# A change to a kernel

A Trainium2 kernel in raw Bass. Each change is traced through the code before it is run; then its result is given, and at the end why.

## The inputs

From the reference program:

~~~python
D_MODEL = 2048
BATCH = 1
SEQ = 256
DEPTH = 1
CHUNK = 64
Q_BLOCK = 128
N_BRANCH = 3
D_RNN = D_MODEL // 2
N_RNN_BLOCKS = 8
RNN_BLOCK = D_RNN // N_RNN_BLOCKS
CONV_WIDTH = 4
LRU_C = 8.0
N_HEADS = 8
HEAD_DIM = 128
D_ATTN = N_HEADS * HEAD_DIM
D_POOL = D_MODEL // 2
POOL_WINDOWS = (2, 4, 8, 16)
N_POOL_GROUPS = 4
POOL_GROUP = D_POOL // N_POOL_GROUPS
D_FF = ((-(-8 * D_MODEL // 3) + 255) // 256) * 256
NORM_EPS = 1e-6
IN_SIZES = (D_RNN, D_RNN, D_ATTN, D_ATTN, D_ATTN, N_HEADS, D_POOL, N_BRANCH * D_MODEL)
D_IN = D_RNN * 2 + D_ATTN * 3 + N_HEADS + D_POOL + N_BRANCH * D_MODEL
MIX_DIM = D_MODEL
RWKV_HEAD = 64
RWKV_DIM = MIX_DIM // 2
RWKV_HEADS = RWKV_DIM // RWKV_HEAD
RWKV_DECAY_LORA = max(32, int(round(1.8 * RWKV_DIM ** 0.5 / 32)) * 32)
RWKV_AAA_LORA = max(32, int(round(1.8 * RWKV_DIM ** 0.5 / 32)) * 32)
RWKV_MV_LORA = max(32, int(round(0.6 * RWKV_DIM ** 0.5 / 32)) * 32)
RWKV_GN_EPS = RWKV_HEAD * 1e-5
RWKV_L2_EPS = 1e-12
GDN_HEAD = 128
def setup_inputs(seed=0):
    out = dict(first_inputs(seed))
    for name, value in second_inputs(seed + 1).items():
        if name != "x":
            out[name + "_2"] = value
    return out
def setup_inputs(seed=0):
    import zlib
    import numpy as np
    out = dict(_drawn_inputs(seed))
    spreads = {}
    factors = {'b_rg': 37.67,
     'b_ig': 23.467,
     'rwkv_w_up_2': 8.0,
     'rwkv_a0_2': 3.591,
     'rwkv_k_k_2': 11.164,
     'rwkv_k_a_2': 2.701,
     'rwkv_r_k_2': 3.451,
     'rwkv_ln_w_2': 2.86,
     'rwkv_ln_b_2': 8.0,
     'gdn_norm_w_2': 3.067}
    for name, (base, spread) in spreads.items():
        noise = np.random.default_rng([zlib.crc32(name.encode()), seed]).standard_normal(out[name].shape)
        drawn = base * np.exp(spread * noise) if base else spread * noise
        out[name] = __import__('jax').numpy.asarray(drawn.astype(out[name].dtype))
    for name, factor in factors.items():
        out[name] = (out[name] * factor).astype(out[name].dtype)
    return out
~~~

## The kernel

This version passes the check below. Parts that the changes do not touch are left out, as marked.

~~~python
from contextlib import ExitStack
import concourse.bass as bass
from concourse import mybir
F32 = mybir.dt.float32
F32R = mybir.dt.float32r
ALU = mybir.AluOpType
ACT = mybir.ActivationFunctionType
AX_X = mybir.AxisListType.X
P = 128
T = 256
D = 2048
KT = D // P
NT = 8
H = 8
# ... lines 15 to 18 left out
KB = 1024
# ... lines 20 to 24 left out
        self.strips, self.bodies, self.sources = strips, bodies, sources
        ring, hi = self.ring, self.hi
        self.per = sum(n for n, _ in strips)
        self.base = before.base + before.per * before.bodies if before else 0
# ... lines 29 to 33 left out
        at = 0
# ... lines 35 to 47 left out
def build(nc, a, out):
    ctx = ExitStack()
    with ctx:
        base = -(-nc.sbuf_base // 64) * 64
        RING, XO, HHO, HLO, HO = base, base + 48 * KB, base + 64 * KB, base + 80 * KB, base + 96 * KB
        WO = base + 112 * KB
        CO = WO + 80 * KB
        used = {}
        def at(name, shape, off, dt=F32):
            return nc.alloc_sbuf_tensor_at(name, shape, dt, offset=off)
        const_at = [CO]
        def const(name, shape, dt=F32):
            n = 4
            for s in shape[1:]:
                n *= s
            t = at(name, shape, const_at[0], dt)
            const_at[0] += -(-n // 32) * 32
            assert const_at[0] <= nc.sbuf_usable_end, name
            return t
# ... lines 67 to 69 left out
        def bank(b):
            return psum[:, b, :]
# ... lines 72 to 82 left out
        U = {0: at("u_in", [P, KT, T], HO), 1: at("u_ffn", [P, KT, T], WO + 32 * KB)}
# ... lines 84 to 91 left out
        TO = WO + 48 * KB
# ... lines 93 to 101 left out
        gated_sum = at("gated_sum", [P, 2, CN], TO + 24 * KB)
        Fh = at("ffn_hi", [P, FT, T], HO, F32R)
        Fl = at("ffn_lo", [P, FT, T], HO + FT * KB, F32R)
# ... lines 105 to 113 stand in the diff
        ssq = const("sum_squares", [P, 2, 4])
        ssq2 = const("sum_squares_gained", [P, 2, 4])
        rcol, rcol1 = const("rstd_col", [P, 2]), const("rstd_col_final1", [P, 2])
        lam8 = const("lam8", [P, NT])
# ... lines 118 to 130 stand in the diff
        w_rg = at("w_rg_s", [P, NT, P], WO + 24 * KB)
# ... lines 132 to 138 stand in the diff
        groups = [[("g_mix", 16), ("conv_w", 32), ("conv_b", 8), ("b_rg", 8), ("b_ig", 8), ("lru_lambda", 8),
# ... lines 140 to 144 left out
        for g in groups:
            spans.append((ncols, sum(k for _, k in g)))
            for n, k in g:
                col[n] = ncols
# ... lines 149 to 157 stand in the diff
                                                     chunk_masks[:, 7, :], chunk_masks[:, 8, :])
# ... lines 159 to 164 stand in the diff
        CH = 64
# ... lines 166 to 182 left out
        kk, rw_tmp, bonus = slot("kk", HO), slot("rw_scratch", HO + 8 * KB), slot("bonus", HHO + 8 * KB)
# ... lines 184 to 196 left out
        y_rw = Vw
# ... lines 198 to 204 stand in the diff
        GU = (16, 64)
        x_gc, xt_gc = slot("gd_x_chunks", TO + 4 * KB, GU), slot("gd_xt_chunks", R2, GU)
# ... lines 207 to 212 left out
        o_g, o_sq = slot("gd_o", HO + 8 * KB), slot("gd_o_sq", TO)
# ... lines 214 to 219 left out
        def bc(m, n):
            return m[:].unsqueeze(1).to_broadcast([P, n, P])
# ... lines 222 to 235 stand in the diff
# ... lines 236 to 238 left out
        def step(name):
            e, k = step_of[name]
            made[e] += 1
            assert made[e] == k, name
            return step_sem[e]
        def at_step(name):
            e, k = step_of[name]
            return step_sem[e], k
        sems = {}
        def S(name):
            if name not in sems:
                sems[name] = sem(name)
            return sems[name]
# ... lines 252 to 254 left out
        par_landed = sem("params_landed")
# ... lines 256 to 263 left out
        ffn_silu, ffn_up, ffn_turned, rows_read, col_ready = (
# ... lines 265 to 267 left out
        mw_landed, mix_tables = sem("mixer_weights_landed"), sem("mixer_tables_built")
# ... lines 269 to 274 left out
        f_rows = sem("f_rows")
# ... lines 276 to 334 left out
            def settle(ins):
                n[0] += 1
                ins.then_inc(chain[name], 1)
                e.wait_ge(chain[name], n[0])
            return settle
        def loops(e, g, body, last=None):
# ... lines 341 to 349 left out
        def _(sp):
# ... lines 351 to 356 left out
            for g, tile in zip(groups, rows):
                r = 0
                for n, k in g:
# ... lines 360 to 365 left out
                    elif n == "rwkv_mu_2":
                        sp.dma_start(tile[r + 26:r + 27, 0:32], src[26 * P:3360].rearrange("(r c) -> r c", r=1)).then_inc(par_landed, 16)
                        sp.dma_start(tile[r:r + 26, :], src[0:26 * P].rearrange("(r c) -> r c", c=P)).then_inc(par_landed, 16)
# ... lines 369 to 372 left out
                    sp.dma_start(tile[r:r + k, :], src).then_inc(par_landed, 16)
# ... lines 374 to 380 stand in the diff
            def load(g, i, j0=0, j1=None):
                for j, src in list(enumerate(g.sources(i)))[j0:j1]:
                    wait(sp, chunks_used, g.chunk(i, j) - g.ring + 1)
                    sp.dma_start(raw[j % g.ring][:], src).then_inc(landed[j % g.ring], 16)
            def loads(g, last=None):
                loops(sp, g, lambda i: load(g, i), last)
            load(in1, 0, j0=4)
# ... lines 388 to 394 stand in the diff
# ... lines 395 to 398 left out
            sp.dma_start(gain_row[:], a["g_final"].unsqueeze(0).to_broadcast([P, D])).then_inc(gain_landed, 16)
# ... lines 400 to 439 left out
        def _(gp):
# ... lines 441 to 446 stand in the diff
                             pattern=[[-1, P]], channel_multiplier=1).then_inc(consts, 1)
            gp.affine_select(out=causal[:], in_=causal[:], compare_op=ALU.is_ge, fill=NEG, base=0,
                             pattern=[[-1, P]], channel_multiplier=1).then_inc(consts, 1)
# ... lines 450 to 452 left out
            for g, w in enumerate((2, 4, 8, 16)):
                for t in range(w - 1):
                    last = gp.memset(recip_cnt[:, g, t:t + 1], 1.0 / (t + 1))
            last.then_inc(mix_tables, 1)
# ... lines 457 to 473 stand in the diff
# ... lines 474 to 491 left out
            gp.wait_ge(chunks_used, dn1.end)
# ... lines 493 to 498 stand in the diff
            gp.wait_ge(S("rw_gram"), 20)
            gp.memset(state[:], 0.0).then_inc(S("rw_state"), 1)
            for half in range(2):
                hs = slice(4 * half, 4 * half + 4)
                for o, g, base, cm in ((0, x_g, -1, 1), (1, aqk, 0, -1)):
                    v = g[:].rearrange("p (c h) n -> p c h n", c=2)[:, :, hs, :]
                    gp.wait_ge(S("gd_gam"), 2 * half + o + 1)
                    gp.affine_select(out=v, in_=v, compare_op=ALU.is_ge, fill=0.0, base=base, pattern=[[0, 2], [0, 4], [-cm, P]],
                                     channel_multiplier=cm).then_inc(S("gd_gam_masked"), 1)
# ... lines 508 to 511 left out
        def _(pe):
# ... lines 513 to 520 left out
            tr(bank(0)[:, 0:KT], g_rows[:], ident[0:KT, 0:KT]).then_inc(g_turned, 1)
            def first_turn(q):
                pe.wait_ge(x_piece[q], 16)
                wait(pe, n_u, q - 1)
# ... lines 525 to 531 stand in the diff
# ... lines 532 to 677 left out
# ... lines 678 to 684 stand in the diff
# ... lines 685 to 730 left out
# ... lines 731 to 736 stand in the diff
                wait(pe, sc_exp, h - 1)
                s = bank(4 + h % 2)
                for t in range(2):
# ... lines 740 to 747 stand in the diff
# ... lines 748 to 808 left out
            def sums_of_heads(o, cols, src):
# ... lines 810 to 818 stand in the diff
                for n in range(n0, n1):
                    last = mm(bank(b0 + (n - n0) // 2)[:, (n % 2) * T:(n % 2 + 1) * T], m[:], src[:, n, :], start=(n % 2 == 0),
                              stop=True, skip_group_check=True)
                return last
            def token_scalars():
                pe.wait_ge(*at_step("g_out"))
                pe.wait_ge(*at_step("gd_cum"))
                pe.wait_ge(*at_step("gd_beta"))
                once = ident[0:2 * H, 0:2 * H].rearrange("p (h r) -> p h r", r=2)[:, :, 0]
                for c in range(2):
                    tk = slice(c * P, (c + 1) * P)
# ... lines 830 to 833 left out
            def in2_body(i):
                j = 0
                for s in range(2):
                    wait(pe, strips_out, in2.strip(i, s) - 1)
                    for c in range(4):
# ... lines 839 to 857 left out
                        if i == 3 and j == 0:
# ... lines 859 to 868 stand in the diff
                            head_sums(rw_tmp, 4, head_ones).then_inc(step("rk_sum"), 1)
# ... lines 870 to 881 stand in the diff
                tk = slice(cp * P, (cp + 1) * P)
# ... lines 883 to 939 left out
            for k in range(5):
# ... lines 941 to 947 left out
# ... lines 948 to 954 stand in the diff
                        tk = slice(c * P, (c + 1) * P)
# ... lines 956 to 1047 left out
            for k in range(5):
# ... lines 1049 to 1054 left out
                elif k == 2:
# ... lines 1056 to 1062 stand in the diff
                        tk = slice(c * P, (c + 1) * P)
# ... lines 1064 to 1071 left out
                    turn_v(0)
# ... lines 1073 to 1089 stand in the diff
                pe.wait_ge(S("gd_x_out"), 10 + b + 1)
# ... lines 1091 to 1127 left out
            def outputs():
                pe.wait_ge(S("gd_vn"), 1)
                for h in range(H):
# ... lines 1131 to 1134 left out
                    last = mm(b[:, o + P:o + T], v_new[:, h, :], aqk[:, 8 + h, :], start=False, stop=True, skip_group_check=True)
# ... lines 1136 to 1146 stand in the diff
# ... lines 1147 to 1149 left out
        def _(act):
# ... lines 1151 to 1387 left out
            A(gb[:], row_sums[:], ACT.Exp).then_inc(step("gd_eg_rows"), 1)
            act.wait_ge(*at_step("kk"))
            A(rw_tmp[:], kk[:], ACT.Square).then_inc(step("kk_sq"), 1)
# ... lines 1391 to 1395 left out
# ... lines 1396 to 1402 stand in the diff
            A(kk[:], cum[:], ACT.Exp).then_inc(step("e_plus"), 1)
# ... lines 1404 to 1410 left out
# ... lines 1411 to 1417 stand in the diff
# ... lines 1418 to 1420 left out
            for cp in range(2):
                for m, dst in enumerate((at_tok, bt_tok)):
                    act.wait_ge(S("rw_tok"), 4 * cp + m + 1)
                    A(dst[:, cp, :], psum[:, 2 * m:2 * m + 2, :].rearrange("p b n -> p (b n)"), ACT.Copy).then_inc(S("rw_ab_tok_out"), 1)
# ... lines 1425 to 1479 left out
            for m in range(4):
# ... lines 1481 to 1487 stand in the diff
# ... lines 1488 to 1491 left out
            act.wait_ge(S("gd_xt_made"), 1)
# ... lines 1493 to 1503 left out
            for b in range(4):
# ... lines 1505 to 1511 stand in the diff
# ... lines 1512 to 1526 left out
        def _(dve):
# ... lines 1528 to 1586 left out
            def softplus_series(tmp, w2, res):
                settle(V.tensor_scalar(res, w2, 1.0 / 17, None, ALU.mult))
                for m in range(15, 1, -2):
                    settle(V.scalar_tensor_tensor(res, res, 1.0 / m, w2, ALU.add, ALU.mult))
                settle(V.scalar_tensor_tensor(res, res, 1.0, tmp, ALU.add, ALU.mult))
# ... lines 1592 to 1597 left out
            def softplus_end(z, tmp, res):
                settle(V.tensor_scalar(tmp, z, 0.0, None, ALU.max))
                settle(V.scalar_tensor_tensor(res, res, 2.0, tmp, ALU.mult, ALU.add))
            def softplus(n, z, e, tmp, w2, res, meanwhile=None):
# ... lines 1602 to 1604 left out
# ... lines 1605 to 1610 stand in the diff
                    V.tensor_tensor(dst[:, bass.ds(i * 8 + s * 4, 4), :], pair(s % 2), rstds(), ALU.mult).then_inc(strips_out, 1)
# ... lines 1612 to 1634 left out
            def pool_level(w, src, dst, n0):
                V.tensor_tensor(dst[:, n0:, w:], src[:, n0:, w:], src[:, n0:, 0:T - w], ALU.add)
                settle(V.tensor_copy(dst[:, n0:, 0:w], src[:, n0:, 0:w]))
            pin = proj[:, 5 * NT:6 * NT, :]
# ... lines 1639 to 1647 stand in the diff
            V.scalar_tensor_tensor(spt[1][:], spt[0][:], -1.0, spt[0][:], ALU.mult, ALU.max).then_inc(sp_abs, 1)
            V.memset(ones8[:], 1.0)
            chunks(in1, 0, 6, 7)
            softplus_argument(0, spt[1][:], spt[2][:], spt[3][:])
            softplus_series(spt[2][:], spt[3][:], lam8[:])
            chunks(in1, 0, 7, 8)
# ... lines 1654 to 1660 stand in the diff
# ... lines 1661 to 1730 left out
            V.tensor_tensor(t1b[:], t1b[:], ry, ALU.mult).then_inc(step("rnn_out"), 1)
# ... lines 1732 to 1740 stand in the diff
            V.tensor_tensor(yl[0][:], t1b[:], yh[0][:].bitcast(F32), ALU.subtract).then_inc(y_ready, 1)
# ... lines 1742 to 1752 stand in the diff
# ... lines 1753 to 1949 left out
            V.tensor_scalar(gn[0][:], row_sums[:], dtb[:], None, ALU.add).then_inc(step("ab_out"), 1)
            V.tensor_copy(lp[:, 0:2, :], bank(6).rearrange("p (k n) -> p k n", k=2))
            V.tensor_copy(lp[0:32, 2, :], bank(7)[0:32, 0:T]).then_inc(step("lora_out"), 1)
# ... lines 1953 to 1978 left out
            shifted(0).then_inc(step("r_shifted"), 1)
            chunks(in2, 2, 3, 4)
            dve.wait_ge(*at_step("gd_expA"))
# ... lines 1982 to 1990 stand in the diff
# ... lines 1991 to 1993 left out
            dve.wait_ge(*at_step("reset_built"))
# ... lines 1995 to 2001 left out
            V.tensor_tensor(ld[:], cum[:], ld[:], ALU.subtract).then_inc(step("l_prev"), 1)
# ... lines 2003 to 2008 left out
# ... lines 2009 to 2015 stand in the diff
            for n in range(NT):
                last = V.tensor_scalar(rw_tmp[:, n, :], a_lr[:, n, :], -1.0, pcol("rwkv_k_a_2", n), ALU.add, ALU.mult)
            settle(last)
# ... lines 2019 to 2025 stand in the diff
            for n in range(NT):
                last = V.scalar_tensor_tensor(rw_tmp[:, n, :], Rw[:, n, :], pcol("rwkv_r_k_2", n), Kw[:, n, :], ALU.mult, ALU.mult)
            last.then_inc(step("rk"), 1)
            chunks(in2, 3, 7, 8)
            dve.wait_ge(*at_step("kk_bc"))
            V.tensor_tensor(v4(kk[:]), psum[:, 4:8, :], v4(kk[:]), ALU.mult).then_inc(step("kk_out"), 1)
# ... lines 2032 to 2071 left out
            chunks(in2, 5, 5, 6)
# ... lines 2073 to 2082 stand in the diff
            dve.wait_ge(*at_step("gd_silu_v"))
            f(5, 0)
            f(5, 1)
            V.tensor_copy(Rt, kk[:]).then_inc(step("rw_fm"), 1)
            dve.wait_ge(*at_step("l2_bc"))
# ... lines 2088 to 2206 left out
# ... lines 2207 to 2217 stand in the diff
            normed(1)
# ... lines 2219 to 2221 left out
                last = V.tensor_tensor(q_g[:, h, :], cv[:, h // 2, P:T], bank(2 + h // 4)[:, (h % 4) * P:(h % 4 + 1) * P], ALU.mult)
# ... lines 2223 to 2229 stand in the diff
                V.tensor_copy(z_low[64:P, u, :].rearrange("p u n -> p (u n)"), bank(b)[64:P, :]).then_inc(S("gd_z_low_out"), 1)
# ... lines 2231 to 2248 left out
            V.tensor_tensor(v_new[:].rearrange("p k n -> p (k n)"), u_g[:, 8:16, :].rearrange("p k n -> p (k n)"),
                            psum[:, 2:4, :].rearrange("p b n -> p (b n)"), ALU.subtract).then_inc(S("gd_vn"), 1)
            chunks(wo2, 0, 1, 2)
            zz = proj2[:, 40:48, :]
            for b in range(4):
                dve.wait_ge(S("gd_o_sq"), b + 1)
                n = slice(2 * b, 2 * b + 2)
                last = V.scalar_tensor_tensor(o_g[:, n, :].rearrange("p k n -> p (k n)"), bank(b), pcol("gdn_norm_w_2"),
# ... lines 2257 to 2265 stand in the diff
                V.tensor_tensor(v4(yfin[:, 8 + 4 * q:12 + 4 * q, :]), v4(o_g[:, 4 * q:4 * q + 4, :]), psum[:, 6:8, :],
                                ALU.mult).then_inc(y2_made, 1)
            for q in range(2):
                dve.wait_ge(y2_hi, 2 + q)
                k = slice(8 + 4 * q, 12 + 4 * q)
                V.tensor_tensor(Ml[1][:, k, :], yfin[:, k, :], Mh[:, k, :].bitcast(F32), ALU.subtract).then_inc(y2_parts, 1)
# ... lines 2272 to 2314 left out
~~~

## The check

Each version is built for the chip and then run in the instruction-level simulator with its race detector on. The run must end, and the outputs must be finite and agree with the reference within bounds. A version can fail by a data race, a semaphore race, a deadlock, NaN or inf, wrong values, a read of memory that it has not written, or a refusal by the build. The simulator fills memory that was never written with NaN and refuses most reads of bytes that still belong to an earlier tile. The race detector takes semaphore waits and drains, with what follows from them, as order. Queue order serves between TensorE's matmuls and transposes, except in the row-tile case below; on another engine it does not order a compute instruction's write after an earlier compute instruction's read, whatever the distance. It also counts as data races, when nothing orders them, two engines on one PSUM bank and 32-partition quadrant, reads included; two matmuls from different row tiles of one tiling mode into one bank and quadrant; and two Pool instructions in which different Q7 cores both read or both write the same 16 partitions, the cores being counted from each operand's start partition. A wait on an engine's compute instruction covers its earlier compute instructions. Most reads of SBUF or PSUM bytes last written under another tensor's name are refused, padding included.

## Change 1, to the kernel above

~~~diff
--- before.py
+++ after.py
@@ -105,9 +105,11 @@
         act_gate = at("ffn_act", [P, 2, CN], HO + 2 * FT * KB)
         act_up = at("ffn_act_up", [P, 2, CN], HO + 2 * FT * KB + 4 * KB)
         ident = const("ident", [P, P])
+        pair_at = const_at[0]
         ones = const("ones", [P, P])
         causal_at = const_at[0]
-        causal = const("causal", [P, P])
+        causal, causal_r = const("causal", [P, P]), at("causal_r", [P, P], causal_at, F32R)
+        low_rows = const("low_rows", [64, 1])
         par1 = const("par1", [P, 316])
         rstd_at = const_at[0]
         rstd = const("rstd", [P, T])
@@ -118,13 +120,16 @@
         g_first = const("g_mix_col", [P, KT])
         g_rows = at("g_mix_rows", [KT, P], WO + 75 * KB)
         spt = [const(f"sp_tmp{n}", [P, NT]) for n in range(4)]
-        fT = [at(f"f_tmp{n}", [2 * H, T], TO + KB * n) for n in range(4)]
+        fT = [at(f"f_tmp{n}", [4 * H, T], TO + KB * n) for n in range(4)]
         ones_at = const_at[0]
-        ones8 = const("ones_rows", [2 * H, T])
+        ones8 = const("ones_rows", [4 * H, T])
+        row_sums_at = const_at[0]
         row_sums = const("row_sums", [2 * H, T])
-        bfor = const("b_forget_col", [2 * H, 1])
+        f_sums = at("forget_sums", [4 * H, T], row_sums_at)
+        bfor = const("b_forget_col", [4 * H, 1])
         wf_at = const_at[0]
         wf = const("w_forget", [P, KT, H])
+        ident_r = const("ident_r", [P, P], F32R)
         neg_max = const("neg_max", [P, 4])
         rowsum = const("rowsum", [P, 4])
         rows = [at(f"param_rows{n}", [P, P], WO + 76 * KB + 512 * n) for n in range(3)]
@@ -132,7 +137,7 @@
         w_ig = at("w_ig_s", [P, NT, P], WO + 28 * KB)
         w_pl = at("w_pool_s", [P, 4, 2, 256], WO + 32 * KB)
         recip_cnt = at("recip_cnt", [P, 4, T], WO + 16 * KB)
-        wf2 = at("w_forget_twice", [P, KT, 2 * H], TO)
+        wf2 = at("w_forget_rows", [P, KT, 4 * H], TO)
         probs = at("probs", [P, 2, 384], TO)
         probsT = at("probs_t", [P, 2, 384], TO + 3 * KB)
         vtok = at("v_tokens", [P, 2, 1024], HO + 8 * KB)
@@ -149,9 +154,11 @@
                 ncols += k
         def pcol(name, k=0, rows=P):
             return par1[0:rows, col[name] + k:col[name] + k + 1]
-        sel = const("head_rows", [2 * H, 8 * P])
-        hsel, hsel_pair = at("head_cols", [P, NT, 2 * H], wf_at), at("head_cols_pair", [P, NT, 2 * H], causal_at)
-        head_rstd = at("head_rstd", [2 * H, T], rstd_at)
+        sel_at = const_at[0]
+        sel = const("head_rows", [64, 8 * P])
+        sel_r = at("head_rows_r", [64, 8 * P], sel_at, F32R)
+        hsel, hsel_pair = at("head_cols", [P, NT, 4 * H], wf_at), at("head_cols_pair", [P, NT, 4 * H], pair_at)
+        head_rstd, head_rstd_r = at("head_rstd", [64, T], rstd_at), at("head_rstd_r", [64, T], ones_at, F32R)
         chunk_masks = const("chunk_masks", [P, 10, 64])
         chunk_masks_upper = at("chunk_masks_upper", [P, 10, 64], WO + 24 * KB)
         low_c, low0_t_c, upper_strict, upper_incl = ([chunk_masks[:, n, :] for n in range(6)], chunk_masks[:, 6, :],
@@ -159,6 +166,7 @@
         chunk_eye = chunk_masks[:, 9, :]
         head_ones = const("head_ones64", [P, P])
         chunk_decay = const("chunk_decay", [P, NT, 4])
+        f_rows_r = at("forget_rows_r", [4 * H, T], const_at[0], F32R)
         gb = const("gdn_b", [2 * H, T])
         alog, dtb = const("gdn_A_log_col", [2 * H, 1]), const("gdn_dt_col", [2 * H, 1])
         tokp = const("gdn_token_scalars", [P, 12, H])
@@ -198,7 +206,9 @@
         gn_sq = slot("gn_squares", WO)
         cv = proj2[:, 24:40, :]
         gn = [at(f"gdn_small{n}", [2 * H, T], HO + 8 * KB + KB * n) for n in range(8)]
-        kk_rows, l2_rows = at("kk_rows", [2 * H, T], ones_at), at("l2_rows", [2 * H, T], ones_at)
+        kk_rows, l2_rows = at("kk_rows", [64, T], ones_at), at("l2_rows", [64, T], ones_at)
+        kk_rows_r, l2_rows_r = at("kk_rows_r", [64, T], row_sums_at, F32R), at("l2_rows_r", [64, T], row_sums_at, F32R)
+        UP = slice(32, 64)
         l2s = slot("gdn_l2", TO + 16 * KB, (8, T))
         x_g, aqk = slot("gd_x", HLO, (16, P)), slot("gd_aqk_t", TO + 8 * KB, (16, P))
         nt_g, xt_g = slot("gd_nt", HO + 8 * KB, (16, P)), slot("gd_xt", TO + 16 * KB, (16, P))
@@ -222,14 +232,14 @@
         def bcc(m, n):
             return m.unsqueeze(1).to_broadcast([P, n, 64])
         STEPS = {
-            "gpsimd": ["rows_cleared", "masks_built", "reset_built"],
+            "gpsimd": ["rows_cleared", "masks_built", "pair_built", "reset_built"],
             "tensor": ["lora_mm", "lora_turned", "zw_mm", "za_mm", "g_mm", "gd_tok", "kk_sum", "kk_bc", "rk_sum", "gd_l2", "l2_bc",
                 "gd_g_rows0", "gd_g_rows1", "gd_gram", "gd_nt0", "gd_nt1", "gd_nt2", "gd_nt3", "gn_mean0", "gn_mean1", "gd_v_t0", "gd_v_t1", "gd_v_t2",
                 "gd_v_t3", "gn_var", "gd_k_t0", "gd_k_t1", "gn_bc0", "gn_bc1", "gd_eg", "gd_qk_gram", "gd_z_low0", "gd_z_low1", "gd_x_low0", "gd_x_low1", "gd_u0",
                 "gd_u1", "gd_u2", "gd_u3", "gd_w", "gd_s", "gd_ws", "gd_o0", "gd_o1", "gd_o2", "gd_o3", "gd_o_sum", "gd_o_bc0", "gd_o_bc1"],
             "scalar": ["lora_tok", "lora_act", "gd_beta", "gd_expA", "ld_out", "a_out", "g_out", "gd_eg_rows", "kk_sq", "gd_tok_exp",
                 "e_prev", "kk_root", "e_plus", "e_minus", "gd_sig_qk", "gd_sq", "gd_l2_root", "gd_sig_v", "gate_kept", "at_kept"],
-            "vector": ["wf_spread", "f_raw", "rnn_out", "x_rescaled", "lora_lo", "ab_out", "lora_out", "lora_in", "kk", "r_shifted", "gd_cum",
+            "vector": ["wf_spread", "f_raw", "rnn_out", "rows_rounded", "x_rescaled", "lora_lo", "ab_out", "lora_out", "lora_in", "kk", "r_shifted", "gd_cum",
                 "gd_tok_out", "l_prev", "gd_scalars", "kk_mean", "kk_rows", "rk", "kk_out", "at_made", "rw_bonus", "gd_cv_qk", "rt_made",
                 "gd_silu_qk", "bt_made", "gd_cv_v", "gd_l2_mean", "l2_rows", "kw_made", "gd_silu_v", "rw_fm", "gd_qk"],
         }
@@ -374,7 +384,8 @@
                     r += k
             with nc.allow_non_contiguous_dma(reason="8 values"):
                 for r in range(2):
-                    sp.dma_start(bfor[r:2 * H:2, :], a["b_forget"].rearrange("a h -> h a")).then_inc(par_landed, 16)
+                    for r0 in (0, 2 * H):
+                        sp.dma_start(bfor[r0 + r:r0 + 2 * H:2, :], a["b_forget"].rearrange("a h -> h a")).then_inc(par_landed, 16)
                     sp.dma_start(alog[r:2 * H:2, :], a["gdn_A_log_2"].rearrange("a h -> h a")).then_inc(par_landed, 16)
                     sp.dma_start(dtb[r:2 * H:2, :], a["gdn_dt_bias_2"].rearrange("a h -> h a")).then_inc(par_landed, 16)
                 sp.dma_start(wf[:], w_in[:, :, 5120:5128]).then_inc(par_landed, 16)
@@ -388,7 +399,11 @@
             sp.dma_start(w_rg[:], a["w_rg"][0].rearrange("n c d -> c n d")).then_inc(mw_landed, 16)
             sp.dma_start(w_ig[:], a["w_ig"][0].rearrange("n c d -> c n d")).then_inc(mw_landed, 16)
             sp.dma_start(w_pl[:], a["w_pool"][0].rearrange("g (t p) d -> p g t d", p=P)).then_inc(mw_landed, 16)
-            for i in range(1, in1.bodies):
+            load(in1, 1)
+            sp.wait_ge(mix_tables, 2)
+            for r in range(2 * H, 64, 2 * H):
+                sp.dma_start(sel[r:r + 2 * H, :], sel[0:2 * H, :]).then_inc(S("head_rows_copied"), 16)
+            for i in range(2, in1.bodies):
                 load(in1, i)
             for i in range(mer.bodies):
                 load(mer, i)
@@ -441,6 +456,7 @@
             settle = settler(gp, "gpsimd")
             gp.memset(rows[1][:], 0.0).then_inc(step("rows_cleared"), 1)
             gp.memset(ident[:], 0.0)
+            gp.memset(low_rows[:], 0.0)
             gp.memset(causal[:], 0.0)
             settle(gp.memset(ones[:], 1.0))
             gp.affine_select(out=ident[:], in_=ident[:], compare_op=ALU.not_equal, fill=1.0, base=0,
@@ -457,17 +473,23 @@
             def keep(m, base, pattern, cm):
                 settle(gp.affine_select(out=m[:], in_=m[:], compare_op=ALU.is_ge, fill=0.0, base=base,
                                         pattern=pattern, channel_multiplier=cm))
-            settle(gp.memset(sel[:], 1.0))
-            keep(sel, 0, [[1, 8 * P]], -64)
-            gp.affine_select(out=sel[:], in_=sel[:], compare_op=ALU.is_ge, fill=0.0, base=63, pattern=[[-1, 8 * P]],
+            settle(gp.affine_select(out=low_rows[:], in_=low_rows[:], compare_op=ALU.is_ge, fill=-1.0, base=47, pattern=[[0, 1]],
+                                    channel_multiplier=-1))
+            gp.affine_select(out=low_rows[0:32, :], in_=low_rows[0:32, :], compare_op=ALU.is_ge, fill=-1.0, base=15, pattern=[[0, 1]],
+                             channel_multiplier=-1)
+            sel_rows = sel[0:2 * H, :]
+            settle(gp.memset(sel_rows, 1.0))
+            keep(sel_rows, 0, [[1, 8 * P]], -64)
+            gp.affine_select(out=sel_rows, in_=sel_rows, compare_op=ALU.is_ge, fill=0.0, base=63, pattern=[[-1, 8 * P]],
                              channel_multiplier=64).then_inc(mix_tables, 1)
             gp.wait_ge(ffn_split, FF // CN)
-            for m in (head_ones, hsel, hsel_pair):
+            for m in (head_ones, hsel):
                 settle(gp.memset(m[:], 1.0))
-            keep(hsel, 0, [[P, NT], [-64, 2 * H]], 1)
-            keep(hsel, 63, [[-P, NT], [64, 2 * H]], -1)
-            keep(hsel_pair, 0, [[-2, NT], [1, 2 * H]], 0)
-            keep(hsel_pair, 1, [[2, NT], [-1, 2 * H]], 0)
+            twice = lambda m: m[:].rearrange("p n (m r) -> p n m r", m=2)
+            settle(gp.affine_select(out=twice(hsel), in_=twice(hsel), compare_op=ALU.is_ge, fill=0.0, base=0,
+                                    pattern=[[P, NT], [0, 2], [-64, 2 * H]], channel_multiplier=1))
+            settle(gp.affine_select(out=twice(hsel), in_=twice(hsel), compare_op=ALU.is_ge, fill=0.0, base=63,
+                                    pattern=[[-P, NT], [0, 2], [64, 2 * H]], channel_multiplier=-1))
             keep(head_ones, 0, [[-CH, P // CH], [0, CH]], 1)
             keep(head_ones, CH - 1, [[CH, P // CH], [0, CH]], -1)
             def chunk_mask(m, first):
@@ -493,6 +515,12 @@
             settle(gp.memset(chunk_masks_upper[:], 1.0))
             chunk_mask(chunk_masks_upper, CH)
             gp.tensor_tensor(chunk_masks[:], chunk_masks[:], chunk_masks_upper[:], ALU.add).then_inc(step("masks_built"), 1)
+            gp.wait_ge(rows_read, 2)
+            settle(gp.memset(hsel_pair[:], 1.0))
+            settle(gp.affine_select(out=twice(hsel_pair), in_=twice(hsel_pair), compare_op=ALU.is_ge, fill=0.0, base=0,
+                                    pattern=[[-2, NT], [0, 2], [1, 2 * H]], channel_multiplier=0))
+            gp.affine_select(out=twice(hsel_pair), in_=twice(hsel_pair), compare_op=ALU.is_ge, fill=0.0, base=1,
+                             pattern=[[2, NT], [0, 2], [-1, 2 * H]], channel_multiplier=0).then_inc(step("pair_built"), 1)
             gp.wait_ge(*at_step("r_shifted"))
             settle(gp.memset(reset, 1.0))
             gp.memset(reset.rearrange("p k (c t) -> p (k c) t", t=CH)[:, :, 0:1], 0.0).then_inc(step("reset_built"), 1)
@@ -525,7 +553,7 @@
                 turn_x(q, 2 + q % 2, X)
             def turn_params():
                 pe.wait_ge(n_u, 4)
-                pe.wait_ge(par_landed, 16 * (sum(len(g) for g in groups) + 8))
+                pe.wait_ge(par_landed, 16 * (sum(len(g) for g in groups) + 10))
                 for (c, k), tile in zip(spans, rows):
                     last = tr(bank(6)[:, c:c + k], tile[0:k, :], ident[0:k, 0:k])
                 last.then_inc(par_turned, 1)
@@ -678,7 +706,7 @@
             def forget_logits():
                 pe.wait_ge(*at_step("wf_spread"))
                 for k in range(KT):
-                    last = mm(bank(5)[0:2 * H, 0:T], wf2[:, k, :], U[0][:, k, :], start=(k == 0), stop=(k == KT - 1))
+                    last = mm(bank(5)[0:4 * H, 0:T], wf2[:, k, :], U[0][:, k, :], start=(k == 0), stop=(k == KT - 1))
                 last.then_inc(f_logits, 1)
             def pool_products():
                 pe.wait_ge(*at_step("f_raw"))
@@ -731,6 +759,7 @@
             q, kk = proj[:, 2 * NT:3 * NT, :], proj[:, 3 * NT:4 * NT, :]
             def scores(h):
                 if h == 0:
+                    pe.wait_ge(*at_step("rows_rounded"))
                     pe.wait_ge(f_rows, 1)
                     pe.wait_ge(mix_tables, 2)
                     pe.wait_ge(i_sig, NT)
@@ -740,8 +769,8 @@
                     n, o = (t + 1) * P, t * P
                     dst = s[:, t * P:t * P + n]
                     mm(dst, q[:, h, o:o + P], kk[:, h, 0:n], start=(t == 0), stop=False, skip_group_check=True)
-                    mm(dst, sel[:, h * P:(h + 1) * P], row_sums[:, 0:n], start=False, stop=False, skip_group_check=True)
-                    last = mm(s[:, t * P + o:t * P + n], ident[:], causal[:], start=False, stop=True, skip_group_check=True)
+                    mm(dst, sel_r[0:4 * H, h * P:(h + 1) * P], f_rows_r[:, 0:n], start=False, stop=False, skip_group_check=True)
+                    last = mm(s[:, t * P + o:t * P + n], ident_r[:], causal_r[:], start=False, stop=True, skip_group_check=True)
                 last.then_inc(sc_mm, 1)
             def turn(h):
                 pe.wait_ge(sc_p, h + 1)
@@ -810,9 +839,9 @@
                 for n in range(NT):
                     last = mm(o, cols[:, n, :], src[:, n, :], start=(n == 0), stop=(n == NT - 1), skip_group_check=True)
                 return last
-            def over_heads(b0, rows, n0=0, n1=NT):
+            def over_heads(b0, rows, n0=0, n1=NT, heads=sel_r[UP, :]):
                 for n in range(n0, n1):
-                    last = mm(bank(b0 + (n - n0) // 2)[:, (n % 2) * T:(n % 2 + 1) * T], sel[:, n * P:(n + 1) * P], rows[:],
+                    last = mm(bank(b0 + (n - n0) // 2)[:, (n % 2) * T:(n % 2 + 1) * T], heads[:, n * P:(n + 1) * P], rows,
                               start=(n % 2 == 0), stop=True, skip_group_check=True)
                 return last
             def head_sums(src, b0, m, n0=0, n1=NT):
@@ -859,10 +888,10 @@
                             pe.wait_ge(*at_step("masks_built"))
                             pe.wait_ge(*at_step("gd_tok_out"))
                             pe.wait_ge(*at_step("kk_sq"))
-                            sums_of_heads(bank(6)[0:2 * H, 0:T], hsel, rw_tmp).then_inc(step("kk_sum"), 1)
+                            sums_of_heads(bank(6)[UP, 0:T], hsel, rw_tmp).then_inc(step("kk_sum"), 1)
                         if i == 3 and j == 5:
                             pe.wait_ge(*at_step("kk_rows"))
-                            over_heads(4, kk_rows).then_inc(step("kk_bc"), 1)
+                            over_heads(4, kk_rows_r[UP, :]).then_inc(step("kk_bc"), 1)
                         if i == 4 and j == 0:
                             pe.wait_ge(*at_step("rk"))
                             pe.wait_ge(*at_step("kk_out"))
@@ -870,12 +899,13 @@
                         if i == 5 and j == 4:
                             pe.wait_ge(*at_step("rw_bonus"))
                             pe.wait_ge(*at_step("gd_sq"))
-                            sums_of_heads(bank(4)[0:2 * H, 0:T], hsel_pair, l2s).then_inc(step("gd_l2"), 1)
+                            pe.wait_ge(*at_step("pair_built"))
+                            sums_of_heads(bank(4)[UP, 0:T], hsel_pair, l2s).then_inc(step("gd_l2"), 1)
                         j += 1
             for i in range(in2.bodies):
                 in2_body(i)
             pe.wait_ge(*at_step("l2_rows"))
-            over_heads(4, l2_rows).then_inc(step("l2_bc"), 1)
+            over_heads(4, l2_rows_r[UP, :]).then_inc(step("l2_bc"), 1)
             pe.wait_ge(strips_out, in2.sbase + in2.ns * in2.bodies)
             pe.wait_ge(*at_step("kw_made"))
             for cp in range(2):
@@ -948,7 +978,7 @@
                 inverse_x(k, 3)
                 if k < 2:
                     pe.wait_ge(S("gd_fall"), 2 * k)
-                    over_heads(2, row_sums, 4 * k, 4 * k + 4).then_inc(step(f"gd_g_rows{k}"), 1)
+                    over_heads(2, row_sums[:], 4 * k, 4 * k + 4, sel_r[0:2 * H, :].bitcast(F32)).then_inc(step(f"gd_g_rows{k}"), 1)
                 elif k == 2:
                     pe.wait_ge(S("gd_fall"), 4)
                     for c in range(2):
@@ -1056,7 +1086,7 @@
                     turn_k(1)
                 elif k == 3:
                     pe.wait_ge(S("gn_m"), 1)
-                    over_heads(2, head_rstd, 4, 8).then_inc(step("gn_bc1"), 1)
+                    over_heads(2, head_rstd_r[UP, :], 4, 8).then_inc(step("gn_bc1"), 1)
                 else:
                     pe.wait_ge(S("gd_qg"), 1)
                     for c in range(2):
@@ -1073,17 +1103,17 @@
                 elif k == 1:
                     pe.wait_ge(S("gn_sq"), 2)
                     pe.wait_ge(S("gd_v_beta"), 4)
-                    sums_of_heads(bank(2)[0:2 * H, 0:T], hsel, gn_sq).then_inc(step("gn_var"), 1)
+                    sums_of_heads(bank(2)[UP, 0:T], hsel, gn_sq).then_inc(step("gn_var"), 1)
                     turn_k(0)
                 elif k == 2:
                     pe.wait_ge(S("gd_k_out"), 2)
                     pe.wait_ge(S("gn_rows"), 1)
-                    over_heads(2, head_rstd, 0, 4).then_inc(step("gn_bc0"), 1)
+                    over_heads(2, head_rstd_r[UP, :], 0, 4).then_inc(step("gn_bc0"), 1)
                 elif k == 3:
                     pe.wait_ge(S("gn_m"), 2)
                     pe.wait_ge(*at_step("gd_eg_rows"))
                     for h in range(H):
-                        last = mm(bank(2 + h // 4)[:, (h % 4) * P:(h % 4 + 1) * P], sel[:, h * P:(h + 1) * P], gb[:, P:T],
+                        last = mm(bank(2 + h // 4)[:, (h % 4) * P:(h % 4 + 1) * P], sel_r[0:2 * H, h * P:(h + 1) * P].bitcast(F32), gb[:, P:T],
                                   start=(h % 4 == 0), stop=True, skip_group_check=True)
                     last.then_inc(step("gd_eg"), 1)
             for b in range(2):
@@ -1136,11 +1166,11 @@
                     if h % 2:
                         last.then_inc(step(f"gd_o{h // 2}"), 1)
                 pe.wait_ge(S("gd_o_sq"), 4)
-                sums_of_heads(bank(6)[0:2 * H, 0:T], hsel_pair, o_sq).then_inc(step("gd_o_sum"), 1)
+                sums_of_heads(bank(6)[UP, 0:T], hsel_pair, o_sq).then_inc(step("gd_o_sum"), 1)
                 pe.wait_ge(S("gd_o_rows"), 1)
-                over_heads(6, head_rstd, 0, 4).then_inc(step("gd_o_bc0"), 1)
+                over_heads(6, head_rstd_r[UP, :], 0, 4).then_inc(step("gd_o_bc0"), 1)
                 pe.wait_ge(y2_made, 1)
-                over_heads(6, head_rstd, 4, 8).then_inc(step("gd_o_bc1"), 1)
+                over_heads(6, head_rstd_r[UP, :], 4, 8).then_inc(step("gd_o_bc1"), 1)
             values()
             last_turn = out_product(wo2, y2_parts, 0, 3, (None, state_product, outputs))
             ups(up2, 1, 3, last_turn)
@@ -1396,7 +1426,7 @@
             A(ld[:], ld[:], ACT.Exp).then_inc(step("e_prev"), 1)
             chunks(in2, 3, 1, 4)
             act.wait_ge(*at_step("kk_mean"))
-            A(kk_rows[:], kk_rows[:], ACT.Sqrt).then_inc(step("kk_root"), 1)
+            A(kk_rows[UP, :], kk_rows[UP, :], ACT.Sqrt).then_inc(step("kk_root"), 1)
             chunks(in2, 3, 4, 8)
             chunks(in2, 4, 0, 4)
             act.wait_ge(*at_step("at_made"))
@@ -1411,7 +1441,7 @@
             A(l2s[:], cv[:, 0:8, :], ACT.Square).then_inc(step("gd_sq"), 1)
             chunks(in2, 5, 4, 7)
             act.wait_ge(*at_step("gd_l2_mean"))
-            A(l2_rows[:], l2_rows[:], ACT.Sqrt).then_inc(step("gd_l2_root"), 1)
+            A(l2_rows[UP, :], l2_rows[UP, :], ACT.Sqrt).then_inc(step("gd_l2_root"), 1)
             chunks(in2, 5, 7, 8)
             act.wait_ge(*at_step("gd_cv_v"))
             A(cv[:, 8:16, :], spare, ACT.Sigmoid).then_inc(step("gd_sig_v"), 1)
@@ -1481,7 +1511,7 @@
                 scaled_v(m)
             scaled_k(0)
             act.wait_ge(S("gn_mean_sq"), 1)
-            A(head_rstd[:], head_rstd[:], ACT.Sqrt).then_inc(S("gn_root"), 1)
+            A(head_rstd[UP, :], head_rstd[UP, :], ACT.Sqrt).then_inc(S("gn_root"), 1)
             scaled_k(1)
             chunk_hi(0)
             chunk_hi(1)
@@ -1505,7 +1535,7 @@
                 act.wait_ge(*at_step(f"gd_o{b}"))
                 A(o_sq[:, 2 * b:2 * b + 2, :].rearrange("p k n -> p (k n)"), bank(b), ACT.Square).then_inc(S("gd_o_sq"), 1)
             act.wait_ge(S("gd_o_mean"), 1)
-            A(head_rstd[:], head_rstd[:], ACT.Sqrt).then_inc(S("gd_o_root"), 1)
+            A(head_rstd[UP, :], head_rstd[UP, :], ACT.Sqrt).then_inc(S("gd_o_root"), 1)
             for q in range(2):
                 act.wait_ge(y2_made, q + 1)
                 A(Mh[:, 8 + 4 * q:12 + 4 * q, :], yfin[:, 8 + 4 * q:12 + 4 * q, :], ACT.Copy).then_inc(y2_hi, 1)
@@ -1605,6 +1635,12 @@
                 softplus_argument(n, e, tmp, w2)
                 softplus_series(tmp, w2, res)
                 softplus_end(z, tmp, res)
+            def split_rows(rows, r, p):
+                settle(V.tensor_copy(r[p, :], rows[p, :]))
+                return V.scalar_tensor_tensor(r[p, :], r[p, :].bitcast(F32), low_rows[p, :], rows[p, :], ALU.mult, ALU.add)
+            def inverse_rows(rows, r):
+                settle(V.reciprocal(rows[UP, :], rows[UP, :]))
+                return split_rows(rows, r, UP)
             def to_proj(g, dst):
                 def f(i, s):
                     strip_done(dve, g, i, s)
@@ -1639,9 +1675,11 @@
             flat = lambda t: t.rearrange("p k n -> p (k n)")
             chunks(in1, 0, 4, 5)
             to_slot(0, 0)
-            dve.wait_ge(par_landed, 16 * (sum(len(g) for g in groups) + 8))
-            V.tensor_copy(wf2[:].rearrange("p k (m r) -> p (k m) r", r=2),
-                          wf[:].rearrange("p k m -> p (k m)").unsqueeze(2).to_broadcast([P, KT * H, 2])).then_inc(step("wf_spread"), 1)
+            dve.wait_ge(par_landed, 16 * (sum(len(g) for g in groups) + 10))
+            for m in range(2):
+                last = V.tensor_copy(wf2[:, :, 2 * H * m:2 * H * (m + 1)].rearrange("p k (h r) -> p k h r", r=2),
+                                     wf[:].unsqueeze(3).to_broadcast([P, KT, H, 2]))
+            last.then_inc(step("wf_spread"), 1)
             chunks(in1, 0, 5, 6)
             c0 = col["lru_lambda"]
             settle(V.tensor_scalar(spt[0][:], par1[:, c0:c0 + NT], -1.0, None, ALU.mult))
@@ -1654,7 +1692,7 @@
             softplus_end(spt[0][:], spt[2][:], lam8[:])
             V.tensor_scalar(lam8[:], lam8[:], -8.0, None, ALU.mult).then_inc(lam_ready, 1)
             dve.wait_ge(f_logits, 1)
-            V.tensor_tensor(row_sums[:], bank(5)[0:2 * H, 0:T], rstd[0:2 * H, :], ALU.mult).then_inc(step("f_raw"), 1)
+            V.tensor_tensor(f_sums[:], bank(5)[0:4 * H, 0:T], rstd[0:4 * H, :], ALU.mult).then_inc(step("f_raw"), 1)
             chunks(in1, 1, 0, 1)
             to_slot(0, 1)
             chunks(in1, 1, 1, 2)
@@ -1732,9 +1770,13 @@
             chunks(in1, 4, 7, 8)
             chunks(in1, 5, 0, 1)
             to_slot(4, 1)
+            dve.wait_ge(S("head_rows_copied"), 48)
+            V.tensor_copy(ident_r[:], ident[:])
+            V.tensor_copy(causal_r[:], causal[:])
+            V.tensor_copy(sel_r[:], sel[:]).then_inc(step("rows_rounded"), 1)
             chunks(in1, 5, 1, 2)
             dve.wait_ge(*at_step("f_raw"))
-            settle(V.tensor_scalar(fT[0][:], row_sums[:], bfor[:], -1.0, ALU.add, ALU.mult))
+            settle(V.tensor_scalar(fT[0][:], f_sums[:], bfor[:], -1.0, ALU.add, ALU.mult))
             V.scalar_tensor_tensor(fT[1][:], fT[0][:], -1.0, fT[0][:], ALU.mult, ALU.max).then_inc(sp_abs, 1)
             chunks(in1, 5, 2, 3)
             dve.wait_ge(y_hi, 2)
@@ -1742,11 +1784,12 @@
             chunks(in1, 5, 3, 4)
             softplus_argument(1, fT[1][:], fT[2][:], fT[3][:])
             chunks(in1, 5, 4, 5)
-            softplus_series(fT[2][:], fT[3][:], row_sums[:])
+            softplus_series(fT[2][:], fT[3][:], f_sums[:])
             chunks(in1, 5, 5, 6)
-            softplus_end(fT[0][:], fT[2][:], row_sums[:])
-            settle(V.tensor_tensor_scan(fT[0][:], ones8[:], row_sums[:], 0.0, ALU.mult, ALU.subtract))
-            V.tensor_scalar(row_sums[:], fT[0][:], -1.0, None, ALU.mult).then_inc(f_rows, 1)
+            softplus_end(fT[0][:], fT[2][:], f_sums[:])
+            settle(V.tensor_tensor_scan(fT[0][:], ones8[:], f_sums[:], 0.0, ALU.mult, ALU.subtract))
+            settle(V.tensor_scalar(f_sums[:], fT[0][:], -1.0, None, ALU.mult))
+            split_rows(f_sums, f_rows_r, slice(0, 4 * H)).then_inc(f_rows, 1)
             chunks(in1, 5, 6, 8)
             def row_max(h):
                 dve.wait_ge(sc_mm, h + 1)
@@ -1982,9 +2025,9 @@
             settle(V.tensor_scalar(gn[5][:], gn[4][:], alog[:], -1.0, ALU.mult, ALU.mult))
             for c in range(2):
                 tk = slice(c * P, (c + 1) * P)
-                last = V.tensor_tensor_scan(row_sums[:, tk], ones8[:, tk], gn[5][:, tk], 0.0, ALU.mult, ALU.add)
+                last = V.tensor_tensor_scan(row_sums[:, tk], ones8[0:2 * H, tk], gn[5][:, tk], 0.0, ALU.mult, ALU.add)
             settle(last)
-            V.tensor_scalar(gn[7][:, 0:P], ones8[:, 0:P], row_sums[:, P - 1:P], None, ALU.mult)
+            V.tensor_scalar(gn[7][:, 0:P], ones8[0:2 * H, 0:P], row_sums[:, P - 1:P], None, ALU.mult)
             V.tensor_scalar(gn[5][:], row_sums[:], -1.0, None, ALU.mult).then_inc(step("gd_cum"), 1)
             dve.wait_ge(*at_step("ld_out"))
             settle(V.tensor_scalar(ld[:], ld[:], -0.6065306597126334, None, ALU.mult))
@@ -2009,7 +2052,7 @@
             shift_difference(2)
             chunks(in2, 3, 2, 3)
             dve.wait_ge(*at_step("kk_sum"))
-            V.tensor_scalar(kk_rows[:], bank(6)[0:2 * H, 0:T], 1e-12, None, ALU.add).then_inc(step("kk_mean"), 1)
+            V.tensor_scalar(kk_rows[UP, :], bank(6)[UP, 0:T], 1e-12, None, ALU.add).then_inc(step("kk_mean"), 1)
             settle(shifted(2))
             chunks(in2, 3, 3, 4)
             dve.wait_ge(*at_step("a_out"))
@@ -2019,7 +2062,7 @@
             chunks(in2, 3, 4, 5)
             f(3, 0)
             dve.wait_ge(*at_step("kk_root"))
-            V.reciprocal(kk_rows[:], kk_rows[:]).then_inc(step("kk_rows"), 1)
+            inverse_rows(kk_rows, kk_rows_r).then_inc(step("kk_rows"), 1)
             chunks(in2, 3, 5, 6)
             settle(V.scalar_tensor_tensor(Kw, rw_tmp[:], 1.0, Kw, ALU.add, ALU.mult))
             chunks(in2, 3, 6, 7)
@@ -2073,10 +2116,10 @@
             conv(1, 3).then_inc(step("gd_cv_v"), 1)
             chunks(in2, 5, 6, 7)
             dve.wait_ge(*at_step("gd_l2"))
-            V.tensor_scalar(l2_rows[:], bank(4)[0:2 * H, 0:T], 1e-6, None, ALU.add).then_inc(step("gd_l2_mean"), 1)
+            V.tensor_scalar(l2_rows[UP, :], bank(4)[UP, 0:T], 1e-6, None, ALU.add).then_inc(step("gd_l2_mean"), 1)
             chunks(in2, 5, 7, 8)
             dve.wait_ge(*at_step("gd_l2_root"))
-            V.reciprocal(l2_rows[:], l2_rows[:]).then_inc(step("l2_rows"), 1)
+            inverse_rows(l2_rows, l2_rows_r).then_inc(step("l2_rows"), 1)
             V.tensor_tensor(Kw, Kw, cum[:], ALU.mult).then_inc(step("kw_made"), 1)
             dve.wait_ge(*at_step("gd_sig_v"))
             V.tensor_tensor(cv[:, 8:16, :], cv[:, 8:16, :], spare, ALU.mult).then_inc(step("gd_silu_v"), 1)
@@ -2207,11 +2250,11 @@
             chunk_z(1)
             chunk_x(1)
             dve.wait_ge(*at_step("gn_var"))
-            V.tensor_scalar(head_rstd[:], bank(2)[0:2 * H, 0:T], 1.0 / 64, 64e-5, ALU.mult, ALU.add).then_inc(S("gn_mean_sq"), 1)
+            V.tensor_scalar(head_rstd[UP, :], bank(2)[UP, 0:T], 1.0 / 64, 64e-5, ALU.mult, ALU.add).then_inc(S("gn_mean_sq"), 1)
             chunk_z(2)
             chunk_x(2)
             dve.wait_ge(S("gn_root"), 1)
-            V.reciprocal(head_rstd[:], head_rstd[:]).then_inc(S("gn_rows"), 1)
+            inverse_rows(head_rstd, head_rstd_r).then_inc(S("gn_rows"), 1)
             normed(0)
             chunk_z(3)
             chunk_x(3)
@@ -2223,7 +2266,7 @@
             last.then_inc(S("gd_qg"), 1)
             chunk_x(4)
             dve.wait_ge(S("gd_x_out"), 12)
-            V.memset(head_rstd[:, 0:1], 0.0).then_inc(S("gd_xt_made"), 1)
+            V.memset(head_rstd[UP, 0:1], 0.0).then_inc(S("gd_xt_made"), 1)
             for b in range(2):
                 u = slice(8 * b, 8 * b + 8)
                 dve.wait_ge(*at_step(f"gd_z_low{b}"))
@@ -2257,9 +2300,9 @@
                                               zz[:, n, :].rearrange("p k n -> p (k n)"), ALU.mult, ALU.mult)
             last.then_inc(S("gd_oz"), 1)
             dve.wait_ge(*at_step("gd_o_sum"))
-            V.tensor_scalar(head_rstd[:], bank(6)[0:2 * H, 0:T], 1.0 / P, 1e-6, ALU.mult, ALU.add).then_inc(S("gd_o_mean"), 1)
+            V.tensor_scalar(head_rstd[UP, :], bank(6)[UP, 0:T], 1.0 / P, 1e-6, ALU.mult, ALU.add).then_inc(S("gd_o_mean"), 1)
             dve.wait_ge(S("gd_o_root"), 1)
-            V.reciprocal(head_rstd[:], head_rstd[:]).then_inc(S("gd_o_rows"), 1)
+            inverse_rows(head_rstd, head_rstd_r).then_inc(S("gd_o_rows"), 1)
             dve.wait_ge(S("gd_oz"), 1)
             for q in range(2):
                 dve.wait_ge(*at_step(f"gd_o_bc{q}"))
~~~

### Trace

1. Hunks in order.
- Consts: `pair_at` at `ones`; `causal_r` aliases `causal`; new `low_rows` [64,1].
- `fT`, `ones8`, `bfor` grow to 32 rows; `f_sums` [32,T] aliases `row_sums`; new const `ident_r`.
- `wf2` becomes [P,16,32] at TO.
- `sel` becomes [64,1024], with alias `sel_r`; `hsel` [P,8,32] at `wf_at`; `hsel_pair` at `pair_at`; `head_rstd_r` at `ones_at`.
- `f_rows_r` aliases `gb`.
- `kk_rows`, `l2_rows` get 64 rows; their `_r` forms sit at `row_sums_at`; `UP` = 32:64.
- STEPS gain `pair_built`, `rows_rounded`.
- SP: four `bfor` DMAs instead of two; three copies of `sel` on `head_rows_copied`.
- Pool: `low_rows` built, `sel[0:16]` built, `hsel` doubled, `hsel_pair` built later behind `rows_read`.
- PE: `par_landed` constant +10; 32-row forget logits; scores on float32r operands; `over_heads` on `sel_r[UP]`; sums into `bank(..)[UP]`.
- ACT: four Sqrt on `UP`.
- DVE: `split_rows`, `inverse_rows`, rounding copies, `UP` slices.

2. `par_landed`. The loop over `r` issued 2×3 DMAs and now issues 2×4. With `wf` and the extra `rwkv_mu_2` piece the old count is 6+1+1 = 8, which matches the old constant. The new count is 10, and both waits say 10. `bfor[r0+r:r0+16:2]` for r0 = 0, 16 and r = 0, 1 fills all 32 rows.

3. Step counters. Pool issues `masks_built`, `pair_built`, `reset_built` in the listed order. On DVE `rows_rounded` follows `rnn_out` and precedes the second-layer steps. The asserts in `step` hold.

4. Space. `ident_r` adds 512 B and `low_rows` 32 B per partition; partition growth costs no bytes per row. `sbuf_usable_end` is not printed, so no total can be formed. `hsel` is 8×32×4 = 1024 B at `wf_at`, which covers `wf` (512 B) and `ident_r` (512 B) exactly. `hsel_pair` is 1024 B and covers `ones` and `causal` exactly, stopping before `low_rows`. `wf2` is 2048 B at TO. The forget matmul reads it before `f_logits`, and DVE waits on that before `fT` is written.

5. Is `ident_r` or `causal_r` overwritten while the scores read it? `hsel` is set behind `gp.wait_ge(ffn_split, FF // CN)`, after the first attention. `hsel_pair` now also destroys `ones`, and is set behind `gp.wait_ge(rows_read, 2)`. The last reader of `ones` and the increments of `rows_read` are left out. PE reads `hsel_pair` only after `pair_built`.

6. `low_rows` values. Memset 0, then `47 - p >= 0` keeps rows 0..47 and fills rows 48..63 with -1. On rows 0:32, `15 - p >= 0` keeps 0..15 and fills 16..31 with -1. `split_rows` computes r·low + rows: rows with 0 hold the rounded value, rows with -1 hold the remainder. Both halves meet the same selector rows, so the contraction adds high and low parts. The arithmetic is sound.

7. `low_rows` ordering. The memset is covered by `settle(gp.memset(ones[:], 1.0))`; the first select is settled. The second select carries no increment, but the settle on `sel_rows` and the second `mix_tables` increment cover it. SP waits `mix_tables` 2, its copies raise `head_rows_copied`, and DVE waits for 48 before any `split_rows`. The chain is complete. The neighbours `low_rows[0:32]` and `sel[0:16]` both start at partition 0, so core 0 keeps partitions 0..15 in each.

8. `sel` copies. `range(16, 64, 16)` gives r = 16, 32, 48: three DMAs, 48 in total, and the wait is for the full 48. Sources are rows 0:16, destinations are disjoint. `load(in1, 1)` is issued first, and Pool reaches `mix_tables` 2 with no printed wait on later SP work, so no cycle shows.

9. Rounding copies. `tensor_copy(causal_r, causal)` and `tensor_copy(sel_r, sel)` run in place at the same addresses. Afterwards the bytes carry the `_r` names; every printed later read uses `sel_r` or `causal_r`, including the bitcast views. `rows_rounded` sits on the last copy and covers the two earlier ones, and `scores(0)` waits for it. The DVE read of `causal` follows Pool's write through the chain of step 7.

10. Forget path. `f_sums` is written under its own name from `bank(5)[0:32]`; `rstd[0:32]` lies inside a [P,T] tile. The scan reads `ones8` over 32 rows, all set by `V.memset(ones8[:], 1.0)`. `f_rows_r` is written after a settle and signalled by `f_rows`. `gb` is rewritten by ACT under its own name much later. The score matmul contracts rows 0:32, between two 128-row matmuls; these are different tiling modes, and the row tile starts at 0.

11. Does `kk_rows_r` clobber live `row_sums`? `row_sums` occupies partitions 0..15; `kk_rows_r[UP]` and `l2_rows_r[UP]` write 32..63 of the same bytes. They are disjoint. `kk_rows[UP]` at `ones_at` leaves `ones8[0:16]` intact, and its rows 32..63 are written from PSUM before the Sqrt.

12. Is `l2_rows_r[UP]` written over `kk_rows_r[UP]` in order? PE reads `kk_rows_r` up to `kk_bc`; DVE waits `kk_bc` before `kk_out`, ahead of the l2 split. `l2_rows[UP]` overwrites `kk_rows[UP]`, last read by the instruction that signals `kk_rows`; PE waited on that before `kk_bc`, so the same wait orders it.

13. `head_rstd_r` shares `ones_at` with `l2_rows`. Its first write follows `gn_root`. The last read of `l2_rows` signals `l2_rows`, PE waits on it before `l2_bc`, and DVE waits `l2_bc`. The second write follows `gd_o_sum`, a PE instruction later than `gn_bc0` and `gn_bc1`, whose wait covers them.

14. The dummy `V.memset(head_rstd[UP, 0:1], 0.0)`. Before, PE read `head_rstd`; now the last read is DVE's own `scalar_tensor_tensor` in `split_rows`, which signals `gn_rows`. Is this write after a same-engine read ordered? PE waits `gn_rows` before `gn_bc0` and `gn_bc1`, and `gn_m`, awaited by PE after those matmuls, is not incremented in any printed line; `normed` is left out. The printed `gd_eg` comes later on PE, and DVE reads its banks just before `gd_qg`, ahead of the memset. That read needs a wait on `gd_eg` or on a later PE compute instruction, which would carry the order; the wait line is left out.

15. PE placement. `sums_of_heads` writes partitions 32:64 with a 32-column stationary, a legal column tile; `start` at n = 0 clears that quadrant only. `over_heads` has both operands starting at partition 32, row tile (32,0), output on 128 partitions. Is another row tile of the 32-row mode writing the same bank? `gd_g_rows` (bank 2, tile 0), `gn_bc` (bank 2, tile 32) and `gd_eg` (bank 2, tile 0) are separated by `gd_fall`, `gn_m` and similar waits on readers; `gd_eg` waits `gn_m` 2. After `token_scalars`, PE waits `gd_tok_out` before `kk_sum`. DVE operands in `split_rows` all start at the same partition, 0 or 32.

16. Weighing. No printed line gives a certain fault. Remaining risks are a row-tile conflict with unprinted matmuls, the release of `ones`, and the const budget. The riskiest new access is the memset of `hsel_pair` over `ones` and `causal`, guarded by `gp.wait_ge(rows_read, 2)` and `pair_built`. The version is expected to pass.

Verdict before the run: it passes the check (chance of passing: 66 in 100).

### Result

The version passed the check. It also gave the right result on a Trainium2 chip.

## Why change 1 passed

A near version read memory that it had not written, or went out of bounds:

~~~text
RuntimeError: Attempt to read data for sbuf tensor ones_rows_116 (id: 73) accessed memory that's potentially conflicting with
  - ones_rows_twice_117 (line 57, 
~~~

From that version to this one:

~~~diff
--- before.py
+++ after.py
@@ -123,6 +123,5 @@
         fT = [at(f"f_tmp{n}", [4 * H, T], TO + KB * n) for n in range(4)]
         ones_at = const_at[0]
-        ones8 = const("ones_rows", [2 * H, T])
-        ones_twice = at("ones_rows_twice", [4 * H, T], ones_at)
+        ones8 = const("ones_rows", [4 * H, T])
         row_sums_at = const_at[0]
         row_sums = const("row_sums", [2 * H, T])
@@ -1686,5 +1685,5 @@
             settle(V.tensor_scalar(spt[0][:], par1[:, c0:c0 + NT], -1.0, None, ALU.mult))
             V.scalar_tensor_tensor(spt[1][:], spt[0][:], -1.0, spt[0][:], ALU.mult, ALU.max).then_inc(sp_abs, 1)
-            V.memset(ones_twice[:], 1.0)
+            V.memset(ones8[:], 1.0)
             chunks(in1, 0, 6, 7)
             softplus_argument(0, spt[1][:], spt[2][:], spt[3][:])
@@ -1789,5 +1788,5 @@
             chunks(in1, 5, 5, 6)
             softplus_end(fT[0][:], fT[2][:], f_sums[:])
-            settle(V.tensor_tensor_scan(fT[0][:], ones_twice[:], f_sums[:], 0.0, ALU.mult, ALU.subtract))
+            settle(V.tensor_tensor_scan(fT[0][:], ones8[:], f_sums[:], 0.0, ALU.mult, ALU.subtract))
             settle(V.tensor_scalar(f_sums[:], fT[0][:], -1.0, None, ALU.mult))
             split_rows(f_sums, f_rows_r, slice(0, 4 * H)).then_inc(f_rows, 1)
@@ -2027,7 +2026,7 @@
             for c in range(2):
                 tk = slice(c * P, (c + 1) * P)
-                last = V.tensor_tensor_scan(row_sums[:, tk], ones8[:, tk], gn[5][:, tk], 0.0, ALU.mult, ALU.add)
+                last = V.tensor_tensor_scan(row_sums[:, tk], ones8[0:2 * H, tk], gn[5][:, tk], 0.0, ALU.mult, ALU.add)
             settle(last)
-            V.tensor_scalar(gn[7][:, 0:P], ones8[:, 0:P], row_sums[:, P - 1:P], None, ALU.mult)
+            V.tensor_scalar(gn[7][:, 0:P], ones8[0:2 * H, 0:P], row_sums[:, P - 1:P], None, ALU.mult)
             V.tensor_scalar(gn[5][:], row_sums[:], -1.0, None, ALU.mult).then_inc(step("gd_cum"), 1)
             dve.wait_ge(*at_step("ld_out"))
~~~

The change holds because each read of an aliased buffer comes under the name that last wrote those bytes. The check refuses most reads of bytes last written under another tensor's name, and the near version shows this rule at work.

That version kept `ones8 = const("ones_rows", [2 * H, T])` and laid `ones_rows_twice`, 32 rows, at `ones_at`. The fill was `V.memset(ones_twice[:], 1.0)`, so `ones_rows` was never written under its own name. The message names the two tensors but not the instruction. The refused read is likely `tensor_tensor_scan(row_sums[:, tk], ones8[:, tk], ...)` before `gd_cum`.

This version has one tensor, `const("ones_rows", [4 * H, T])`, filled by `V.memset(ones8[:], 1.0)`. The forget scan reads all 32 rows, and the later reads take `ones8[0:2 * H, ...]`. The other names at `ones_at` are written on `UP`, partitions 32 to 63, after or apart from those reads. In the kernel before the change, the fill and the reads shared the name `ones8` too.

In the near version the bytes would likely have held 1.0, so the refusal comes from the check's naming rule; no chip run of that version is shown.

The trace in hindsight. The forecast was right. Step 10 traced the forget scan's read of `ones8` to `V.memset(ones8[:], 1.0)`, though no step traced the reads before `gd_cum` by name, and step 11 kept rows 0 to 15 apart from the `UP` writes. Step 16 ranked the `hsel_pair` memset as the riskiest access, while the near version broke on the naming at `ones_at`. Steps 4, 5, 14 and 15 rested on left-out lines: the space limit, the last reader of `ones`, the wait on `gd_eg` before the `head_rstd` memset and unprinted matmuls. The pass settles those doubts for the check, and the chip run gave the right result.

To carry over. When a buffer is widened or aliased at the same offset, check that every later read uses the name under which those bytes were last written; a slice of one wider tensor satisfies this, a second name filled in its place does not where a later read still uses the first name.
